# A change to a kernel

A Trainium2 kernel in Tile. Each change is traced through the code before it is run; then its result is given, and at the end why.

## The inputs

From the reference program:

~~~python
D_MODEL = 1024
BATCH = 1
SEQ = 512
DEPTH = 1
CHUNK = 64
N_MEM = 256
HEAD_DIM = 64
FOX_HEADS = 8
CHUNK_HEADS = 8
FOX_WIDTH = FOX_HEADS * HEAD_DIM
CHUNK_WIDTH = CHUNK_HEADS * HEAD_DIM
IN_COLS = 3 * FOX_WIDTH + FOX_HEADS + 3 * CHUNK_WIDTH
Q_BLOCK = 128
LEFT_CHUNKS = 8
REL_CLIP = 128
NUM_REL = CHUNK + REL_CLIP
MEM_HEADS = 4
MEM_HEAD_DIM = D_MODEL // MEM_HEADS
D_FF = -(-8 * D_MODEL // 768) * 256
EPS = 1e-6
NEG_INF = -1e30
kernel_name = "hybrid_fox_chunkrel_memxattn_block"
_drawn_inputs = setup_inputs
def setup_inputs(seed: int = 0) -> dict:
    key = jax.random.key(seed)
    ks = jax.random.split(key, 24)
    def nrm(k, shape, scale):
        return scale * jax.random.normal(k, shape, jnp.float32)
    def gain(k, n):
        return 1.0 + nrm(k, (DEPTH, n), 0.05)
    s_d = D_MODEL ** -0.5
    w_in = jnp.concatenate([
        nrm(ks[0], (DEPTH, D_MODEL, 3 * FOX_WIDTH), s_d),
        nrm(ks[1], (DEPTH, D_MODEL, FOX_HEADS), 0.1 * s_d),
        nrm(ks[2], (DEPTH, D_MODEL, 3 * CHUNK_WIDTH), s_d),
    ], axis=-1)
    b_fgate = jnp.linspace(3.0, 7.0, FOX_HEADS)[None, :] + nrm(ks[3], (DEPTH, FOX_HEADS), 0.3)
    return {
        "x": jax.random.normal(ks[4], (BATCH, SEQ, D_MODEL), jnp.float32),
        "mem": jax.random.normal(ks[5], (BATCH, N_MEM, D_MODEL), jnp.float32),
        "g_mix_pre": gain(ks[6], D_MODEL),
        "w_in": w_in,
        "b_fgate": b_fgate,
        "rel_bias": nrm(ks[7], (DEPTH, CHUNK_HEADS, NUM_REL), 0.5),
        "g_fox_out": gain(ks[8], FOX_WIDTH),
        "g_chunk_out": gain(ks[9], CHUNK_WIDTH),
        "w_out": nrm(ks[10], (DEPTH, D_MODEL, D_MODEL), s_d),
        "g_mix_post": gain(ks[11], D_MODEL),
        "g_mem_pre": gain(ks[12], D_MODEL),
        "g_mem_kv": gain(ks[13], D_MODEL),
        "w_mem_q": nrm(ks[14], (DEPTH, D_MODEL, D_MODEL), s_d),
        "w_mem_kv": nrm(ks[15], (DEPTH, D_MODEL, 2 * D_MODEL), s_d),
        "w_mem_o": nrm(ks[16], (DEPTH, D_MODEL, D_MODEL), s_d),
        "g_mem_post": gain(ks[17], D_MODEL),
        "g_ffn_pre": gain(ks[18], D_MODEL),
        "w_gate_up": nrm(ks[19], (DEPTH, D_MODEL, 2 * D_FF), s_d),
        "w_down": nrm(ks[20], (DEPTH, D_FF, D_MODEL), D_FF ** -0.5),
        "g_ffn_post": gain(ks[21], D_MODEL),
    }
def setup_inputs(seed=0):
    import zlib
    import numpy as np
    out = dict(_drawn_inputs(seed))
    spreads = {}
    factors = {}
    for name, (base, spread) in spreads.items():
        noise = np.random.default_rng([zlib.crc32(name.encode()), seed]).standard_normal(out[name].shape)
        drawn = base * np.exp(spread * noise) if base else spread * noise
        out[name] = __import__('jax').numpy.asarray(drawn.astype(out[name].dtype))
    for name, factor in factors.items():
        out[name] = (out[name] * factor).astype(out[name].dtype)
    return out
~~~

## The kernel

This version passes the check below. Parts that the changes do not touch are left out, as marked.

~~~python
from contextlib import ExitStack, contextmanager
import concourse.bass as bass
import concourse.tile as tile
from concourse import mybir
from concourse._compat import with_exitstack
from concourse.masks import make_identity
F32 = mybir.dt.float32
F32R = mybir.dt.float32r
AF = mybir.ActivationFunctionType
ALU = mybir.AluOpType
AX = mybir.AxisListType
P = 128
SEQ = 512
D = 1024
NT = SEQ // P
KB = D // P
FF = 2816
FB = FF // P
NMEM = 256
EPS = 1e-6
NEG = -1e30
BIG = 3.0e38
PTS = 384
PTW = 3 * PTS + 512
G_MIX, G_MEMQ, G_MEMKV, G_FFN, G_FOX, G_CHK, B_F = 0, 8, 16, 24, 32, 36, 40
NG = 48
AS_WEIGHTS, AS_MOVING = 16, 48
# ... lines 28 to 47 left out
):
    nc = tc.nc
    act, dve, pool, pe = nc.scalar, nc.vector, nc.gpsimd, nc.tensor
    cst = ctx.enter_context(tc.tile_pool(name="cst", bufs=1))
    wp = ctx.enter_context(tc.tile_pool(name="wp", bufs=2))
    big = ctx.enter_context(tc.tile_pool(name="big", bufs=1))
    ps = ctx.enter_context(tc.tile_pool(name="ps", bufs=1, space=bass.MemoryType.PSUM))
    BANKS = {"a": 3, "s": 2, "t": 2, "o": 1}
    serial = [0]
    def bank(tag):
        serial[0] += 1
        return ps.tile([P, 512], F32, tag=tag, name=f"ps_{tag}{serial[0]}", bufs=BANKS[tag])
    def f32(ap):
        return ap.bitcast(F32)
    rrow = cst.tile([P, SEQ], F32, tag="rrow", name="rrow")
    still = rrow[:, :P]
    dve.memset(still, 0.0)
    ident = cst.tile([P, P], F32, tag="ident", name="ident")
    make_identity(nc, ident)
    ones = cst.tile([P, 1], F32, tag="ones", name="ones")
    dve.memset(ones, 1.0)
    mhalf = cst.tile([P, NT], F32, tag="mhalf", name="mhalf")
    dve.memset(mhalf, -0.5)
    gn = cst.tile([P, NG], F32, tag="gn", name="gn")
    mix_ms = cst.tile([P, 3, NT], F32, tag="mix_ms", name="mix_ms")
    mix_rs = cst.tile([P, NT], F32, tag="mix_rs", name="mix_rs")
    big.tile([P, 80], F32, tag="pad", name="pad_big")
    def gcol(c):
        return gn[:, c : c + 1]
    def small(n, name):
        serial[0] += 1
        return cst.tile([P, n], F32, tag="small" if n <= NT else "wide", name=f"{name}{serial[0]}", bufs=24 if n <= NT else 4)
    @contextmanager
    def later(n):
        tc.cur_priority += n
        try:
            yield
        finally:
            tc.cur_priority -= n
    units = []
    loaded = []
    def load_unit(w, k0, nkb, c0, ncol, dst=None, skip=0):
        u = len(loaded)
        if dst is None:
            def place(name):
                flat = wp.tile([P, KB * 256 + 48], F32R, tag=name, name=f"{name}{u}", bufs=2)
                return flat[:, skip : skip + nkb * ncol].rearrange("p (k n) -> p k n", k=nkb)
# ... lines 95 to 99 left out
        for n in [min(step, nkb - k) for k in range(0, nkb, step)]:
            raw = wp.tile([P, n, ncol], F32, tag="raw", name=f"raw{u}_{j}", bufs=3)
# ... lines 102 to 108 left out
            j += n
        loaded.append((hi, lo))
    used = [0]
    def unit(ahead=1):
        n = used[0]
        used[0] += 1
        while len(loaded) < min(n + 1 + ahead, len(units)):
            load_unit(*units[len(loaded)])
        return loaded[n]
    WHOLE, IN_STEP = (slice(None),), (slice(0, P), slice(P, 256))
    def mm3(dst, sh, sl, mh, ml, first, last, parts=WHOLE):
        pe.matmul(dst, sh, mh, start=first, stop=False)
        pe.matmul(dst, sh, ml, start=False, stop=False)
        for to in parts:
            pe.matmul(dst[:, to], sl, mh[:, to], start=False, stop=last)
    def rstd_of(ms, n, name, r=None):
        r = small(n, name) if r is None else r
        dve.tensor_scalar(out=r, in0=ms, scalar1=EPS, scalar2=None, op0=ALU.add)
        pool.tensor_tensor(out=r, in0=r, in1=mhalf[:, :n], op=ALU.pow)
        return r
    def pre_stats(s, xs, on_act=False):
        ms = small(1, "ms")
        act.activation(xs, s, AF.Square, scale=1.0 / 32.0, accum_out=ms)
        r = rstd_of(ms, 1, "rs")
        if on_act:
            act.activation(xs, s, AF.Copy, scale=r)
        else:
            dve.tensor_scalar(out=xs, in0=s, scalar1=r, scalar2=None, op0=ALU.mult)
    def pre_turn(scaled, gc, dst, full=None):
        n = len(scaled)
        w = n * P
        for k in range(0, KB, 2):
            tp = bank("t")
            for kk in range(2):
                for j in range(n):
                    pe.transpose(
                        tp[:, kk * w + j * P : kk * w + (j + 1) * P],
                        scaled[j][:, (k + kk) * P : (k + kk + 1) * P],
                        ident,
                    )
            for kk in range(2):
                c = gc + k + kk
                h, l = dst(k + kk)
                v = tp[:, kk * w : (kk + 1) * w]
                act.activation(h, v, AF.Copy, scale=gcol(c))
                if full is not None:
                    dve.tensor_scalar(out=full(k + kk), in0=v, scalar1=gcol(c), scalar2=None, op0=ALU.mult)
                    continue
                dve.scalar_tensor_tensor(
                    out=l,
                    in0=v,
                    scalar=gcol(c),
                    in1=f32(h),
                    op0=ALU.mult,
                    op1=ALU.subtract,
                )
    def bcast(g):
        return bass.AP(g.tensor, g.offset, [[0, P], [1, D]])
    def post_norm(y, gb, junk, xin, xout):
        ms = small(1, "pms")
        act.activation(junk, y, AF.Square, scale=1.0 / 32.0, accum_out=ms)
        r = rstd_of(ms, 1, "prs")
        dve.tensor_tensor(out=y, in0=y, in1=gb, op=ALU.mult)
        dve.scalar_tensor_tensor(
            out=xout, in0=y, scalar=r, in1=xin, op0=ALU.mult, op1=ALU.add
        )
    fox_order = (1, 0)
    for side in range(2):
        for g in fox_order if side == 0 else (0, 1):
            c = (0, 1544)[side] + 256 * g
            n = 264 if (side, g) == (0, 1) else 256
            units += [(w_in, 0, KB, c + 1024, n, None, AS_MOVING), (w_in, 0, KB, c, 256), (w_in, 0, KB, c + 512, 256)]
    del units[3], units[0]
    units += [(w_out, 0, 4, 0, 512), (w_out, 0, 4, 512, 512)]
# ... lines 183 to 195 left out
    hTh = big.tile([P, KB, SEQ], F32R, tag="sA", name="hTh")
    hTl = big.tile([P, KB, SEQ], F32R, tag="sB", name="hTl")
    ox = ctx.enter_context(tc.tile_pool(name="ox", bufs=1))
    with tc.tile_pool(name="mix", bufs=1, reuse_waits="tile") as bp:
        xt = ox.tile([P, KB, SEQ], F32, tag="x1", name="xt")
        xs = ox.tile([P, KB, SEQ], F32, tag="x2", name="xs")
        nc.scalar.dma_start(gn, gains)
        warm = small(1, "warm")
        act.activation(warm, ones, AF.Square)
        acc0 = [bank(tag) for tag in ("s", "s", "a", "o")]
        acc1 = [bank("a"), bank("a")]
        warmed = bank("t")
        for j in range(10):
            pe.matmul(warmed[:, :P], still, still, start=True, stop=True)
        def load_x(k, n):
            nc.sync.dma_start(xt[:, k : k + n, :], x_t[k * P : (k + n) * P, :].rearrange("(k p) n -> p k n", p=P))
        def load_v(k, n):
            raw = wp.tile([P, n, 520], F32, tag="raw", name=f"rawv{k}", bufs=3)
            nc.sync.dma_start(raw, w_in[k * P : (k + n) * P, 1024:1544].rearrange("(k p) n -> p k n", p=P))
            return raw
        def feature_rstd(sq, blocks, n, name):
            ss = bank("t")
            for t in range(n):
                for k in blocks:
                    pe.matmul(
                        ss[:, t : t + 1], sq[:, k, t * P : (t + 1) * P], ones,
                        start=k == blocks[0], stop=k == blocks[-1],
                    )
            return rstd_of(ss[:, :n], n, name)
        def spread(r, n):
            rb = bank("t")
            for t in range(n):
                pe.matmul(
                    rb[:, t * P : (t + 1) * P], r[:, t : t + 1].to_broadcast([P, P]), ident, start=True, stop=True
                )
            return rb[:, : n * P]
        vhi, vlo = (
            [[wp.tile([P, KB, 264], F32R, tag=tag, name=f"v{tag}264", bufs=2)]]
            + [[bp.tile([P, 4, 256], F32R, tag=own, name=f"v{tag}256_{j}", bufs=3) for j in range(2)]]
            for tag, own in (("hi", "T"), ("lo", "Q"))
        )
        def at_block(parts, k, n=1):
            each = KB // len(parts)
            return parts[k // each][:, k % each : k % each + n, :]
        halves = (slice(256, 520), slice(0, 256))
        def v_weights(raw, k, n):
            for j, cs in enumerate(halves):
                h = at_block(vhi[j], k, n)
                if k == 0:
                    dve.tensor_copy(h, raw[:, :, cs])
                else:
                    act.copy(h, raw[:, :, cs])
            for j, cs in enumerate(halves):
                dve.tensor_tensor(
                    out=at_block(vlo[j], k, n), in0=raw[:, :, cs], in1=f32(at_block(vhi[j], k, n)), op=ALU.subtract
                )
        def x_block(k):
            act.activation(hTh[:, k, :], xt[:, k, :], AF.Copy, scale=gcol(G_MIX + k))
            dve.scalar_tensor_tensor(
                out=hTl[:, k, :], in0=xt[:, k, :], scalar=gcol(G_MIX + k), in1=f32(hTh[:, k, :]),
                op0=ALU.mult, op1=ALU.subtract,
            )
        def squares(k):
            act.activation(xs[:, k : k + 2, :], xt[:, k : k + 2, :], AF.Square, scale=1.0 / 32.0)
        def add_squares(k, other):
            a = xs[:, k : k + 2, :]
            dve.tensor_tensor(out=a, in0=a, in1=xs[:, other : other + 2, :], op=ALU.add)
        def v_products(k):
            for t in range(NT):
                ts = slice(t * P, (t + 1) * P)
                mm3(acc0[t][:, :264], hTh[:, k, ts], hTl[:, k, ts], vhi[0][0][:, k, :], vlo[0][0][:, k, :], k == 0, k == KB - 1)
            for t in range(NT):
                ts = slice(t * P, (t + 1) * P)
                mm3(
                    acc1[t // 2][:, (t % 2) * 256 : (t % 2 + 1) * 256], hTh[:, k, ts], hTl[:, k, ts],
                    at_block(vhi[1], k)[:, 0, :], at_block(vlo[1], k)[:, 0, :], k == 0 and t % 2 == 0, k == KB - 1 and t % 2 == 1,
                )
        load_x(0, 1)
        raws = {0: load_v(0, 1)}
        load_x(1, 1)
        raws[1] = load_v(1, 1)
        load_x(2, 2)
        raws[2] = load_v(2, 2)
        load_x(4, 2)
        load_x(6, 2)
        for k, n in ((0, 1), (1, 1), (2, 2), (4, 2), (6, 2)):
            if k not in raws:
                raws[k] = load_v(k, n)
            for j in range(k, k + n):
                x_block(j)
            v_weights(raws[k], k, n)
            if k:
                squares(k if k > 1 else 0)
            if k in (2, 6):
                add_squares(k - 2, k)
            if k == 6:
                add_squares(0, 4)
                dve.tensor_tensor(out=xs[:, 0, :], in0=xs[:, 0, :], in1=xs[:, 1, :], op=ALU.add)
            for j in range(k, k + n):
                v_products(j)
                if j == 6:
                    rcol = feature_rstd(xs, range(1), NT, "rx")
        act.copy(rrow, spread(rcol, NT))
        def v_tile(name):
            return bp.tile([P, NT, 4, 128], F32R, tag="V", name=f"V{name}", bufs=2)
        def raw_v(v, t, a, r):
            a4 = a.rearrange("p (h d) -> p h d", h=4)
            act.activation(v[:, t, :, 0:64], a4, AF.Copy, scale=r)
            dve.scalar_tensor_tensor(
                out=v[:, t, :, 64:128], in0=a4, scalar=r, in1=f32(v[:, t, :, 0:64]),
                op0=ALU.mult, op1=ALU.subtract,
            )
        z = cst.tile([P, NT, 8], F32, tag="z", name="z")
        first_v = [v_tile("01"), v_tile("00")]
        for t in range(NT):
            r = rcol[:, t : t + 1]
            raw_v(first_v[0], t, acc0[t][:, :256], r)
            dve.scalar_tensor_tensor(
                out=z[:, t, :], in0=acc0[t][:, 256:264], scalar=r, in1=gn[:, B_F : B_F + 8],
                op0=ALU.mult, op1=ALU.add,
            )
        for t in range(NT):
            raw_v(first_v[1], t, acc1[t // 2][:, (t % 2) * 256 : (t % 2 + 1) * 256], rcol[:, t : t + 1])
        pts = []
        for b in range(2):
            ph = bp.tile([P, PTW], F32R, tag=f"pth{b}", name=f"pth{b}")
            pl = bp.tile([P, PTW], F32R, tag=f"ptl{b}", name=f"ptl{b}")
            zs = slice(3 * PTS + 256, 3 * PTS + 384)
            pool.memset(f32(ph[:, zs]), 0.0)
            pool.memset(f32(pl[:, zs]), 0.0)
            pts.append((ph, pl))
        def span(t, i):
            if i == 0:
                return t[:, 0:P].rearrange("p (k c) -> p k c", k=1)
            a = t[:, i * P : i * P + PTS * i + P]
            return bass.AP(a.tensor, a.offset, [list(a.ap[0]), [PTS, i + 1], [1, P]])
        def proj_blocks(finish):
            hi, lo = unit()
            for b in range(2):
                acc = bank("a")
                cs = slice(b * P, (b + 1) * P)
                for k in range(KB):
                    mm3(acc, hi[:, k, cs], lo[:, k, cs], hTh[:, k, :], hTl[:, k, :], k == 0, k == KB - 1)
                scaled = bp.tile([P, SEQ], F32, tag="qk", name="qk", bufs=2)
                dve.tensor_tensor(out=scaled, in0=acc, in1=rrow, op=ALU.mult)
                finish(b, scaled)
        H0, H1 = slice(0, 64), slice(64, 128)
        klz, nkl = [], [0]
        for b in range(3):
            l = bp.tile([P, 2, SEQ], F32R, tag=f"L{b}", name=f"L{b}")
            zeros = pool if b == 0 else dve
            zeros.memset(f32(l[H1, 0, :]), 0.0)
            zeros.memset(f32(l[H0, 1, :]), 0.0)
            klz.append(l)
        def group_proj(name):
            q, kt, kl = [], [], []
            if first_v:
                v = first_v.pop(0)
            else:
                v = v_tile(name)
                hi, lo = unit()
                for t in range(NT):
                    ts = slice(t * P, (t + 1) * P)
                    if t % 2 == 0:
                        acc = bank("a")
                    a = acc[:, (t % 2) * 256 : (t % 2 + 1) * 256]
                    for k in range(KB):
                        mm3(a, hTh[:, k, ts], hTl[:, k, ts], hi[:, k, :], lo[:, k, :], k == 0, k == KB - 1)
                    raw_v(v, t, a, rcol[:, t : t + 1])
            def fin_q(b, acc):
                t = bp.tile([P, 2, SEQ], F32R, tag="Q", name=f"Q{name}{b}", bufs=3)
                for h, own, other in ((0, H0, H1), (1, H1, H0)):
                    act.activation(t[own, h, :], acc[own, :], AF.Copy, scale=0.125)
                    dve.scalar_tensor_tensor(
                        out=t[other, h, :],
                        in0=acc[own, :],
                        scalar=0.125,
                        in1=f32(t[own, h, :]),
                        op0=ALU.mult,
                        op1=ALU.subtract,
                    )
                q.append(t)
            def fin_k(b, acc):
                t = bp.tile([P, 2, SEQ], F32R, tag="T", name=f"T{name}{b}", bufs=3)
                l = klz[nkl[0] % len(klz)]
                nkl[0] += 1
                for h, own, other in ((0, H0, H1), (1, H1, H0)):
                    act.copy(t[own, h, :], acc[own, :])
                    dve.tensor_tensor(
                        out=l[own, h, :], in0=acc[own, :], in1=f32(t[own, h, :]), op=ALU.subtract
                    )
                    act.copy(t[other, h, :], acc[own, :])
                kt.append(t)
                kl.append(l)
            proj_blocks(fin_q)
            proj_blocks(fin_k)
            return q, kt, kl, v
        def forget_gate():
            def tmp(name):
                return small(NT * 8, name)
            z2 = z.rearrange("p t h -> p (t h)")
            e, u, d = tmp("fe"), tmp("fu"), tmp("fd")
            act.activation(e, z2, AF.Abs)
            act.activation(e, e, AF.Exp, scale=-1.0)
            dve.tensor_scalar(out=u, in0=e, scalar1=1.0, scalar2=None, op0=ALU.add)
            dve.tensor_scalar(out=d, in0=u, scalar1=-1.0, scalar2=None, op0=ALU.add)
# ... lines 402 to 409 left out
            for t in range(NT):
                pe.transpose(tz[0:8, t * P : (t + 1) * P], z[:, t, :], ident)
            zero = bp.tile([P, SEQ], F32, tag="P", name="fzero", bufs=3)[0:8, :]
            pool.memset(zero, 0.0)
            c = bp.tile([P, SEQ], F32, tag="P", name="fc", bufs=3)[0:8, :]
            dve.tensor_tensor_scan(out=c, data0=tz[0:8, :], data1=zero, initial=0.0, op0=ALU.add, op1=ALU.add)
            c40 = bp.tile([P, SEQ], F32R, tag="c40", name="c40")
# ... lines 417 to 419 left out
            sel = cst.tile([P, 8], F32R, tag="sel", name="sel")
# ... lines 421 to 429 left out
            ct = cst.tile([P, NT, 8], F32, tag="ct", name="ct")
            tp = bank("t")
            for t in range(NT):
                pe.transpose(tp[:, t * 8 : (t + 1) * 8], c[:, t * P : (t + 1) * P], ident[0:8, 0:8])
            dve.tensor_copy(ct, tp[:, : NT * 8].rearrange("p (t h) -> p t h", t=NT))
            return c40, sel, ct
        def fox_bias(h, c40, sel, ct):
            acc = bank("s")
            pe.matmul(acc, sel[:, h : h + 1].to_broadcast([P, P]), c40, start=True, stop=True)
            tiles = []
            for i in range(NT):
                n = (i + 1) * P
                t = bp.tile([P, SEQ], F32, tag="bi", name=f"fb{h}_{i}", bufs=4)
# ... lines 443 to 454 left out
        def chunk_bias(h):
            t = bp.tile([P, SEQ], F32, tag="bi", name=f"cb{h}", bufs=4)
            nc.sync.dma_start(t, rel[h])
            pool.memset(t[0:64, SEQ - 64 : SEQ], NEG)
            return [t[:, SEQ - (i + 1) * P :] for i in range(NT)]
        nhead = [0]
        def head(q, kt, kl, v, vh, h, bias, o):
            ph, pl = pts[nhead[0] % 2]
            nhead[0] += 1
            own, other = ((H0, H1), (H1, H0))[h]
            for i in range(NT):
                n = (i + 1) * P
                w = max(n, 256)
                ts = slice(i * P, n)
                s = bank("s")
                pe.matmul(s[:, :w], q[:, h, ts], kt[:, h, :w], start=True, stop=False)
                pe.matmul(s[:, :w], q[:, h, ts], kl[:, h, :w], start=False, stop=True)
                p = bp.tile([P, SEQ], F32, tag="P", name=f"p{nhead[0]}_{i}", bufs=3)
                nm, sm, rs = small(1, "nm"), small(1, "sm"), small(1, "rc")
                dve.tensor_tensor_reduce(
                    out=p[:, :n],
                    in0=s[:, :n],
                    in1=bias[i],
                    scale=-1.0,
                    scalar=BIG,
                    op0=ALU.add,
                    op1=ALU.min,
                    accum_out=nm,
                )
                act.activation(p[:, :n], p[:, :n], AF.Exp, bias=nm, scale=-1.0, accum_out=sm)
                dve.reciprocal(rs, sm)
                dve.tensor_scalar(out=p[:, :n], in0=p[:, :n], scalar1=rs, scalar2=None, op0=ALU.mult)
                tp = bank("t")
                for k in range(i + 1):
                    pe.transpose(tp[:, k * P : (k + 1) * P], p[:, k * P : (k + 1) * P], ident)
                t3 = tp[:, :n].rearrange("p (k c) -> p k c", c=P)
                act.copy(span(ph, i), t3)
                dve.tensor_tensor(out=span(pl, i), in0=t3, in1=f32(span(ph, i)), op=ALU.subtract)
            with later(100):
                acc = bank("o")
                for k in range(NT):
                    a = min(k * P, SEQ - 256)
                    for m in (ph, pl):
                        pe.matmul(
                            acc[:, a:],
                            v[:, k, vh, :],
# ... lines 501 to 504 left out
                tmp = bp.tile([P, SEQ], F32, tag="ot", name=f"ot{nhead[0]}", bufs=1)
                act.copy(tmp[own, :], acc[other, :])
                dve.tensor_tensor(out=o[own, :], in0=acc[own, :], in1=tmp[own, :], op=ALU.add)
        def pair_out(o, gc, oh, ol, sq, first, total):
            act.activation(oh, o, AF.Copy, scale=gcol(gc))
            dve.scalar_tensor_tensor(
                out=ol, in0=o, scalar=gcol(gc), in1=f32(oh), op0=ALU.mult, op1=ALU.subtract
            )
            if first:
                pool.tensor_tensor(out=sq, in0=o, in1=o, op=ALU.mult)
            else:
                pool.tensor_tensor(out=o, in0=o, in1=o, op=ALU.mult)
                pool.tensor_tensor(out=total, in0=sq, in1=o, op=ALU.add)
        def group_rs(sq, name):
            ss = bank("t")
            for t in range(NT):
                pe.matmul(ss[:, t : t + 1], sq[:, t * P : (t + 1) * P], ones, start=True, stop=True)
            ms = small(NT, "gms")
            dve.tensor_scalar(
                out=ms, in0=ss[:, :NT], scalar1=1.0 / 512.0, scalar2=None, op0=ALU.mult
            )
            return rstd_of(ms, NT, name)
        def mem_norm():
            mrow = spread(feature_rstd(msq, range(2), 2, "rm"), 2)
            for k in range(KB):
                dve.scalar_tensor_tensor(
                    out=mm[:, k, :], in0=mm[:, k, :], scalar=gcol(G_MEMKV + k), in1=mrow, op0=ALU.mult, op1=ALU.mult
                )
            act.copy(mT[:, 0], mm)
            dve.tensor_tensor(out=mT[:, 1], in0=mm, in1=f32(mT[:, 0]), op=ALU.subtract)
# ... lines 535 to 540 left out
        for n, (side, g) in enumerate(order):
            with later(-20):
                q, kt, kl, v = group_proj(f"{side}{g}")
            if n == 3:
                mT = big.tile([P, 2, KB, NMEM], F32R, tag="sB", name="mT")
                mm = bp.tile([P, KB, NMEM], F32, tag="V", name="mm", bufs=2)
                nc.gpsimd.dma_start(mm, mem_t.rearrange("(k p) n -> p k n", p=P))
                msq = bp.tile([P, 4, NMEM], F32, tag="T", name="msq", bufs=3)
                for k in range(0, KB, 2):
                    b = msq[:, 2 * (k > 0) : 2 * (k > 0) + 2, :]
                    act.activation(b, mm[:, k : k + 2, :], AF.Square, scale=1.0 / 32.0)
                    if k:
                        pool.tensor_tensor(out=msq[:, 0:2, :], in0=msq[:, 0:2, :], in1=b, op=ALU.add)
            if n == 0:
                gate = forget_gate()
                oh = ox.tile([P, 8, SEQ], F32R, tag="x1", name="oh")
                ol = ox.tile([P, 8, SEQ], F32R, tag="x2", name="ol")
            if n % 2 == 0:
                sqs.append(bp.tile([P, SEQ], F32, tag="sq", name=f"sq{side}", bufs=1))
# ... lines 560 to 562 left out
            for b in range(2):
                pr = 2 * g + b
                o = bp.tile([P, SEQ], F32, tag="o", name=f"o{side}{pr}", bufs=2)
# ... lines 566 to 579 left out
        mix = big.tile([P, NT, D], F32, tag="sA", name="mix")
# ... lines 581 to 592 left out
    with tc.tile_pool(name="cross", bufs=1, reuse_waits="tile") as cp:
        vm = cp.tile([P, 2 * 2 * D + 64], F32R, tag="vm", name="vm")
        vm = vm[:, : 2 * 2 * D].rearrange("p (s t n) -> p s t n", s=2, t=2)
        pt = cp.tile([P, 2 * 2 * SEQ + 64], F32R, tag="pt", name="pt")
        pt = pt[:, : 2 * 2 * SEQ].rearrange("p (s k n) -> p s k n", s=2, k=2)
        up_lo = cp.tile([P, 2176], F32R, tag="up", name="up_lo")
        gb = cp.tile([P, D], F32, tag="xp", name="gb", bufs=2)
        junk = cp.tile([P, D], F32, tag="xp", name="junk", bufs=2)
        kT = cp.tile([P, 2 * KB * NMEM + 64], F32R, tag="kT", name="kT")
        kT = kT[:, AS_MOVING : AS_MOVING + 2 * KB * NMEM].rearrange("p (s k n) -> p s k n", s=2, k=KB)
        hh_ = cp.tile([P, KB * SEQ + 64], F32R, tag="hh", name="hTh2")
        hh_ = hh_[:, : KB * SEQ].rearrange("p (k n) -> p k n", k=KB)
        def quarter(name, dtype=F32R):
            serial[0] += 1
            return cp.tile([P, 1024], dtype, tag="q", name=f"{name}{serial[0]}", bufs=8)
# ... lines 608 to 654 left out
        hl_ = ox.tile([P, KB, SEQ], F32R, tag="x2", name="hTl2")
        qq = ox.tile([P, 2, 2, 2, SEQ], F32R, tag="x1", name="qq")
        def turn(pair):
            cs = slice(pair * 256, (pair + 1) * 256)
            pre_turn(
                [mix[:, 2 * pair + j, :] for j in range(2)], G_MEMQ, lambda k: (hh_[:, k, cs], hl_[:, k, cs])
            )
            for t in (2 * pair, 2 * pair + 1):
                act.activation(
                    junk, mix[:, t, :], AF.Square, scale=1.0 / 32.0, accum_out=mix_ms[:, 2, t : t + 1]
                )
# ... lines 666 to 688 left out
        for h in range(4):
# ... lines 690 to 701 left out
            p = cp.tile([P, NT, NMEM], F32, tag="xp", name=f"xp{h}", bufs=2)
# ... lines 703 to 751 left out
        y = big.tile([P, NT, D], F32, tag="sB", name="y")
        gb2 = cp.tile([P, D], F32, tag="xp", name="gb2", bufs=2)
        junk2 = cp.tile([P, D], F32, tag="xp", name="junk2", bufs=2)
        nc.gpsimd.dma_start(gb2, bcast(g_mem_post))
        wo_tiles.append(
            (
                cp.tile([P, KB, 512], F32R, tag="hh", name="woh"),
                cp.tile([P, KB, 512], F32R, tag="kT", name="wol"),
            )
        )
        gate_w = cp.tile([P, 2 * 2 * D + 64], F32R, tag="vm", name="gate_w")
        up_hi = cp.tile([P, 2 * 2 * SEQ + 64], F32R, tag="pt", name="up_hi")
        for tile_, at in ((gate_w, 0), (gate_w, 2048), (up_hi, 0), (up_lo, 0)):
# ... lines 765 to 771 left out
        bt = [
            ox.tile([P, 2, 2, 4, 256], F32R, tag="x1", name="b1"),
            ox.tile([P, 2, 2, 4, 256], F32R, tag="x2", name="b2"),
# ... lines 775 to 805 left out
        ring_hi = cp.tile([P, 4160], F32R, tag="kT", name="ring_hi")
        ring_lo = cp.tile([P, 4160], F32R, tag="hh", name="ring_lo")
        sums = big.tile([P, 2, 4, 4, P], F32, tag="sB", name="sums")
        raws, places = [0], []
        def load_raw(w, k0, nkb, c0, ncol):
            raws[0] += 1
            if places and w is w_gate_up:
                raw = places[raws[0] % len(places)].rearrange("p (k n) -> p k n", k=nkb)
            else:
                raw = wp.tile([P, nkb, ncol], F32, tag="raw", name=f"fraw{raws[0]}", bufs=3)
            nc.sync.dma_start(
                raw, w[k0 * P : (k0 + nkb) * P, c0 : c0 + ncol].rearrange("(k p) n -> p k n", p=P)
            )
            return raw
        def split(at, src, shape):
            n = 1
            for d in shape.values():
                n *= d
            names = " ".join(shape)
            h, l = (
                r[:, at : at + n].rearrange(f"p ({names}) -> p {names}", **shape) for r in (ring_hi, ring_lo)
            )
            return h, l
        def fill_from(at, shape, src, order=None):
            def fill():
                h, l = split(at, None, shape)
                h2, l2 = (a.rearrange(order) for a in (h, l)) if order else (h, l)
                v = src()
                act.copy(h2, v)
                dve.tensor_tensor(out=l2, in0=v, in1=f32(h2), op=ALU.subtract)
                return h, l
            return fill
        ONE, PAIR = dict(k=4, n=P), dict(c=2, k=4, n=P)
        AT_U, AT_21, AT_43 = (AS_WEIGHTS + 1024 * i for i in (1, 2, 3))
        raw_of, ring = {}, {}
        def column(n):
            return (n % 2) * FF + (n // 2) * 256
        def load_block(n):
            raw_of[n] = [load_raw(w_gate_up, k0, 4, column(n), 256) for k0 in (0, 4)]
        def sum_of(n, i):
            return sums[:, n % 2, i]
        def sums_21(n):
            lower, upper = raw_of[n]
            s2, s1 = sum_of(n, 0), sum_of(n, 1)
            dve.tensor_tensor(out=s1, in0=lower[:, :, P:], in1=upper[:, :, P:], op=ALU.add)
            dve.tensor_tensor(out=s2, in0=s1, in1=lower[:, :, :P], op=ALU.add)
        def sums_34(n):
            lower, upper = raw_of[n]
            dve.tensor_tensor(out=sum_of(n, 3), in0=lower[:, :, :P], in1=lower[:, :, P:], op=ALU.add)
            dve.tensor_tensor(out=sum_of(n + 1, 2), in0=sum_of(n, 0), in1=upper[:, :, :P], op=ALU.add)
        def fill_l0(n):
            ring[n, "l0"] = fill_from(AS_WEIGHTS + 512 * (n % 2), ONE, lambda: raw_of[n][0][:, :, :P])()
        def fill_u(n):
            ring[n, "u"] = fill_from(AT_U, PAIR, lambda: raw_of[n][1], "p c k n -> p k c n")()
        def fill_21(n):
            ring[n, "21"] = fill_from(AT_21, PAIR, lambda: sums[:, n % 2, 0:2])()
        def fill_43(n):
            if n == SEVENS[0]:
                ring[n, "3"] = fill_from(AT_43, ONE, lambda: sum_of(n, 3))()
                return
            h, l = fill_from(AT_43, PAIR, lambda: sums[:, n % 2, 2:4])()
            ring[n - 1, "4"], ring[n, "3"] = (h[:, 0], l[:, 0]), (h[:, 1], l[:, 1])
        def fill_last(n):
            ring[n, "4"] = fill_from(AT_21, ONE, lambda: sum_of(n + 1, 2))()
        def fill_eight(n):
            for k0, at in ((0, AT_21), (1, AT_43)):
                ring[n, k0] = fill_from(at, dict(k=4, n=256), lambda: raw_of[n][k0])()
        SEVENS = range(3, FB)
        items, held = [], []
        def item(at, size, fill):
            items.append((at, at + size, fill))
        SEVEN = (4, 5, 6, 7, 8)
        DOWN = ((0, 1, 2, 3, 4, 5, 6, 7, 8, 9, 10), (0, 4, 5, 6, 7, 8, 1, 2, 3, 9, 10))
        dslot = [0]
        def down_slot():
            dslot[0] += 1
            return 1024 * ((dslot[0] - 1) % 4)
        def seven_down(i, half):
            held = []
            def blocks():
                raw = load_raw(w_down, 2 * i, 2, half * 512, 512).rearrange("p k (m n) -> p (k m) n", m=2)
                held.append(raw)
                return raw
            def direct(at):
                h, l = split(at, None, dict(c=3, n=256))
                raw = blocks()
                for d, a in ((slice(0, 1), slice(0, 1)), (slice(1, 3), slice(2, 4))):
                    act.copy(h[:, d], raw[:, a])
                    dve.tensor_tensor(out=l[:, d], in0=raw[:, a], in1=f32(h[:, d]), op=ALU.subtract)
                return h, l
            def sums_of():
                w = held[0]
                dve.tensor_tensor(out=w[:, 0:2], in0=w[:, 1:4:2], in1=w[:, 0:2], op=ALU.subtract)
                dve.tensor_tensor(out=w[:, 3], in0=w[:, 3], in1=w[:, 0], op=ALU.subtract)
                dve.tensor_tensor(out=w[:, 2], in0=w[:, 2], in1=w[:, 3], op=ALU.subtract)
                return w
# ... lines 902 to 916 left out
        def take(n=1):
            first = taken[0]
            taken[0] += n
            while len(ready) < len(items):
                i = len(ready)
                a, b, fill = items[i]
                if any(j >= first and a < items[j][1] and items[j][0] < b for j in range(max(0, i - 8), i)):
                    break
                if any(a < d and c < b for c, d in held):
                    break
                ready.append(fill())
            return ready[first : first + n]
# ... lines 929 to 935 left out
        places += [wp.tile([P, 1024], F32, tag="raw", name=f"place{i}", bufs=3) for i in range(3)]
        G = cp.tile([P, 2, 2, 256], F32, tag="xp", name="G", bufs=2)
        U = cp.tile([P, 2, 2, 256], F32, tag="xp", name="U", bufs=2)
        gh, gl, gf = {}, {}, []
        def hidden(u):
            if u == 0:
                return G
            if u == 10:
                return U.rearrange("p t b n -> p b t n")
            if u in (1, 8):
                tag, size = {1: ("vm", 4160), 8: ("pt", 2112)}[u]
                gf.append(cp.tile([P, size], F32, tag=tag, name=f"gf{u}"))
            at = (u % 4 if u < 8 else u % 2) * 1024
            return gf[-1][:, at : at + 1024].rearrange("p (b t n) -> p b t n", b=2, t=2)
        def keep(u, dst):
# ... lines 951 to 953 left out
            if u == 10:
                last = cp.tile([P, 2176], F32R, tag="up", name="g10")[:, :2048]
# ... lines 956 to 966 left out
        gf_views = {}
        def halves(a):
            return a.rearrange("p (t n) -> p t n", t=2)
        b11, b21, b12, b22 = bt[0][:, 0], bt[0][:, 1], bt[1][:, 0], bt[1][:, 1]
        t1, t2, t3, t4 = (
            wp.tile([P, 2, 4, 256], F32R, tag=tag, name=f"t{tag}", bufs=2) for tag in ("hi", "hi", "lo", "lo")
        )
        def put(t, f):
            act.copy(t[:, 0], f)
            dve.tensor_tensor(out=t[:, 1], in0=f, in1=f32(t[:, 0]), op=ALU.subtract)
# ... lines 977 to 985 left out
        for pair in range(2):
            ns = slice(pair * 256, (pair + 1) * 256)
            for b in range(2):
                cs = slice(b * P, (b + 1) * P)
                for acc, (wh_, wl_) in zip(accs[b], first_ffn):
                    for k in range(KB):
# ... lines 992 to 995 left out
                        )
        def product(dst, w, b, first=True, last=True, parts=WHOLE, more=False):
            for k in range(4):
                if k:
                    parts = WHOLE
                pe.matmul(dst, w[0][:, k, :], b[:, 0, k, :], start=first and k == 0, stop=False, skip_group_check=more)
                pe.matmul(dst, w[0][:, k, :], b[:, 1, k, :], start=False, stop=False, skip_group_check=more)
                for to in parts:
                    pe.matmul(
                        dst[:, to], w[1][:, k, :], b[:, 0, k, to], start=False, stop=last and k == 3,
                        skip_group_check=more,
                    )
        left, right = slice(0, 256), slice(256, 512)
        def gate_eight(m, acc):
            act.activation(G[:, :, m], halves(acc), AF.Silu)
        def eight(n, done, parts):
            accs = [bank("a"), bank("o")]
            for half, bs in enumerate(((b11, b12), (b21, b22))):
# ... lines 1014 to 1027 left out
        more_room = cp.tile([P, 2176], F32, tag="up", name="more_room")
        places += [more_room[:, i * 1024 : (i + 1) * 1024] for i in range(2)]
        raws[0] = 2
        load_block(4)
        def twice(a):
            return bass.AP(a.tensor, a.offset, [list(a.ap[0]), [0, 2], list(a.ap[-1])])
        gate_early = rrow.rearrange("p (c n) -> p c n", c=2)
        blocks = {}
        class Seven:
            def __init__(self, n):
                self.n, self.u, self.gate = n, n // 2, n % 2 == 0
                self.O = G if self.gate else U
                self.early = gate_early if self.gate else U[:, :, 0]
                self.dst = None if self.gate else hidden(self.u)
                self.x, self.p45, self.p2 = (bank(tag) for tag in ("t", "s", "a"))
                self.u3 = cp.tile([P, 256], F32, tag="v", name="v", bufs=2)
            def p1(self):
                parts = IN_STEP if self.gate and self.u in (2, 4, 6, 8, 10) else WHOLE
                product(self.x[:, left], ring[self.n, "l0"], b11, parts=parts, more=True)
            def copy_early(self, i):
                act.copy(self.early[:, i], self.x[:, left])
            def copy_u3(self):
                act.copy(self.u3, self.x[:, left])
            def p24(self):
                h, l = ring[self.n, "u"]
                product(self.p2[:, left], (h[:, 0], l[:, 0]), b21)
                product(self.p45[:, left], (h[:, 1], l[:, 1]), t4, more=True)
            def p6(self):
                h, l = ring[self.n, "21"]
                product(self.x[:, left], (h[:, 0], l[:, 0]), t2, first=False, more=True)
            def p5(self):
                h, l = ring[self.n, "21"]
                product(self.p45[:, right], (h[:, 1], l[:, 1]), t1, first=False, more=True)
            def p3(self):
                product(self.p45[:, right], ring[self.n, "4"], b22, first=False, more=True)
            def p7(self):
                product(self.x[:, left], ring[self.n, "3"], t3, first=False, more=True)
            def op1(self):
                dve.tensor_tensor(out=self.O[:, :, 1], in0=halves(self.p45), in1=twice(self.u3), op=ALU.add)
            def op2(self):
                dve.tensor_tensor(out=self.O[:, 0, 0], in0=self.p2[:, left], in1=self.early[:, 0], op=ALU.add)
                dve.tensor_tensor(out=self.O[:, 1, 0], in0=self.p45[:, right], in1=self.early[:, 1], op=ALU.add)
            def silu(self, m):
                act.activation(G[:, :, m], G[:, :, m], AF.Silu, scale=(1.0, -1.0)[m])
            def mult(self, m):
                if m == 0:
                    dve.tensor_tensor(out=self.dst[:, 0], in0=G[:, :, 0], in1=U[:, :, 0], op=ALU.mult)
                else:
                    dve.scalar_tensor_tensor(
                        out=self.dst[:, 1], in0=G[:, :, 1], scalar=-1.0, in1=U[:, :, 1], op0=ALU.mult, op1=ALU.mult
                    )
# ... lines 1079 to 1137 left out
        def room(p, tag, n, bufs=1):
            t = p.tile([P, n + 16], F32R, tag=tag, name=f"late{tag}", bufs=bufs)
            return t[:, 16 : 16 + n].rearrange("p (c n) -> p c n", n=256)
# ... lines 1141 to 1147 left out
            def put(d, a):
                act.copy(h[:, d], f[:, a])
                dve.tensor_tensor(out=l[:, d], in0=f[:, a], in1=f32(h[:, d]), op=ALU.subtract)
# ... lines 1151 to 1157 left out
        def late(u, flat):
            h, l = (flat[:, i * 1024 : (i + 1) * 1024] for i in range(2))
            act.copy(h, gf_views[u])
            dve.tensor_tensor(out=l, in0=gf_views[u], in1=f32(h), op=ALU.subtract)
            for b in range(2):
                gh[2 * u + b] = h[:, b * 512 : (b + 1) * 512]
                gl[2 * u + b] = l[:, b * 512 : (b + 1) * 512]
        yd = big.tile([P, NT, D], F32, tag="sB", name="yd")
        def finish_rows(t, r):
            pool.tensor_tensor(out=r, in0=r, in1=mhalf[:, :1], op=ALU.pow)
            for hf in range(2):
                c2 = slice(hf * 512, (hf + 1) * 512)
                dve.scalar_tensor_tensor(
                    out=yd[:, t, c2], in0=(yd[:, t, c2], gained)[hf], scalar=r, in1=xr[:, t, c2],
                    op0=ALU.mult, op1=ALU.add,
                )
                nc.sync.dma_start(out[t * P : (t + 1) * P, c2], yd[:, t, c2])
        ss0 = small(NT, "fss0")
        for half, tail in enumerate((2, 3)):
# ... lines 1177 to 1181 left out
            cuts = []
            def mm(bank_, to, lhs, rhs, end=False):
                first = id(bank_) not in begun
                begun.add(id(bank_))
                if not cuts:
                    mm3(bank_[:, to], lhs[0], lhs[1], rhs[0], rhs[1], first, end)
                    return
                cut, dst = cuts.pop(), bank_[:, to]
                pe.matmul(dst, lhs[0], rhs[0], start=first, stop=False)
                pe.matmul(dst, lhs[0], rhs[1], start=False, stop=False)
                for part in (slice(0, cut), slice(cut, to.stop - to.start)):
                    pe.matmul(dst[:, part], lhs[1], rhs[0][:, part], start=False, stop=end)
            def down(t, i, w, end=False, parts=(slice(0, 512),), dst=None):
                ts = slice(t * P, (t + 1) * P)
                dst = accs[t] if dst is None else dst
                for to in parts:
                    for j in range(2):
                        k = 2 * i + j
                        mm(
                            dst, to, (gh[k][:, ts], gl[k][:, ts]), (w[0][:, j, to], w[1][:, j, to]),
                            end and j == 1 and to is parts[-1],
                        )
            def block(dst, u, a, w, c, end=False):
                for n in range(2):
                    to = slice(n * 256, (n + 1) * 256)
                    b = dst
                    if isinstance(dst, tuple):
                        b, to = accs[dst[0] + n], (left, right)[dst[1]]
                    lhs = [x[:, a, n * P : (n + 1) * P] for x in late7[u]]
                    mm(b, to, lhs, (w[0][:, c], w[1][:, c]), end and n == 1)
            def seven_products(u, last):
                (w,) = take()
                block(p1, u, 0, w, 0, last)
                block((0, 0), u, 1, w, 1)
                block((0, 1), u, 5, w, 2)
                (w,) = take()
                block(p5, u, 6, w, 0, last)
                block(p7, u, 4, w, 1, last)
                block(p6, u, 3, w, 3, last)
                block((2, 0), u, 2, w, 2)
            def gather():
                lt, rt = slice(c0, c0 + 256), slice(c0 + 256, c0 + 512)
                a, b = slice(0, 2), slice(2, 4)
                act.copy(yd[:, a, lt], halves(p1))
                for out_, p, x in (
                    (yd[:, a, rt], p6, yd[:, a, lt]),
                    (yd[:, b, lt], p7, yd[:, a, rt]),
                    (yd[:, b, rt], p5, yd[:, b, lt]),
                    (yd[:, a, rt], p5, yd[:, a, rt]),
                ):
                    dve.tensor_tensor(out=out_, in0=halves(p), in1=x, op=ALU.add)
            body = DOWN[half][: FB // 2 - tail]
            for i in body:
                if i in SEVEN:
# ... lines 1236 to 1238 left out
                    if half == 0 and i == SEVEN[0]:
                        spare = cp.tile([P, 4160], F32R, tag="vm", name="latev")
                        copied = cp.tile([P, 1024], F32, tag="xp", name="f8", bufs=2)
# ... lines 1242 to 1245 left out
                        lows = cp.tile([P, 2112], F32R, tag="pt", name="latep")[:, AS_WEIGHTS:]
# ... lines 1247 to 1250 left out
                        gb3 = cp.tile([P, D], F32, tag="xp", name="gb3", bufs=2)
                        spare3 = cp.tile([P, D], F32, tag="xp", name="spare3", bufs=2)
# ... lines 1253 to 1303 left out
_WEIGHTS = ["w_out", "w_mem_q", "w_mem_kv", "w_mem_o", "w_gate_up", "w_down"]
def kernel(**inputs):
# ... lines 1306 to 1310 left out
    def col(name):
        v = _np.asarray(inputs[name])[0]
        return _np.ascontiguousarray(v.reshape(-1, P).T)
    rb = _np.asarray(inputs["rel_bias"])[0]
    row = _np.concatenate(
        [_np.repeat(rb[:, 191:], 384, 1), rb[:, 190::-1], _np.repeat(rb[:, :1], 64, 1)], 1
    )
# ... lines 1318 to 1340 left out
    for i, a in enumerate(arrs):
        a = _np.ascontiguousarray(a)
        feeds[f"in_{i}_dram"] = a
        args.append(
            nc.dram_tensor(f"in_{i}_dram", a.shape, _mybir.dt.from_np(a.dtype), kind="ExternalInput").ap()
        )
    args.append(nc.dram_tensor("out_0_dram", (SEQ, D), _mybir.dt.float32, kind="ExternalOutput").ap())
# ... lines 1348 to 1352 left out
~~~

## The check

Each version is built for the chip and then run in the instruction-level simulator with its race detector on. The run must end, and the outputs must be finite and agree with the reference within bounds. A version can fail by a data race, a semaphore race, a deadlock, NaN or inf, wrong values, a read of memory that it has not written, or a refusal by the build. The simulator fills memory that was never written with NaN and refuses most reads of bytes that still belong to an earlier tile. Tile gives a tile its slot at its first write; tiles of one tag take their slots in the order in which the code first writes them, while other ready work may be reordered; a deadlock over slots is found when the kernel is built. The race detector takes semaphore waits and drains, with what follows from them, as order. Queue order serves between TensorE's matmuls and transposes, except in the row-tile case below; on another engine it does not order a compute instruction's write after an earlier compute instruction's read, whatever the distance. It also counts as data races, when nothing orders them, two engines on one PSUM bank and 32-partition quadrant, reads included; two matmuls from different row tiles of one tiling mode into one bank and quadrant; and two Pool instructions in which different Q7 cores both read or both write the same 16 partitions, the cores being counted from each operand's start partition. A wait on an engine's compute instruction covers its earlier compute instructions. Most reads of SBUF or PSUM bytes last written under another tensor's name are refused, padding included.

## Change 1, to the kernel above

~~~diff
--- before.py
+++ after.py
@@ -467,7 +467,8 @@
                 w = max(n, 256)
                 ts = slice(i * P, n)
                 s = bank("s")
-                pe.matmul(s[:, :w], q[:, h, ts], kt[:, h, :w], start=True, stop=False)
+                pe.matmul(s[:, :w], q[own, h, ts], kt[own, h, :w], start=True, stop=False)
+                pe.matmul(s[:, :w], q[other, h, ts], kt[other, h, :w], start=False, stop=False)
                 pe.matmul(s[:, :w], q[:, h, ts], kl[:, h, :w], start=False, stop=True)
                 p = bp.tile([P, SEQ], F32, tag="P", name=f"p{nhead[0]}_{i}", bufs=3)
                 nm, sm, rs = small(1, "nm"), small(1, "sm"), small(1, "rc")
~~~

### Trace

1. The diff has one hunk, in `head`. The matmul `pe.matmul(s[:, :w], q[:, h, ts], kt[:, h, :w], start=True, stop=False)` over 128 contraction rows becomes two matmuls. One takes `q[own, h, ts]` with `kt[own, h, :w]` and `start=True`. The other takes `q[other, h, ts]` with `kt[other, h, :w]` and `start=False`. The `kl` matmul with `stop=True` stays. Touched: SBUF tiles of tags "Q" and "T", PSUM tag "s" (2 banks), 64-row slices H0 and H1. No pool, tag, tile size or explicit semaphore changes.

2. Names: `own, other = ((H0, H1), (H1, H0))[h]` stands before the loop in `head`, so both exist. `h` is 0 or 1, since it also indexes dimension 1 of a [P, 2, SEQ] tile. H0 is partitions 0 to 63 and H1 is 64 to 127.

3. Shapes: i=0 gives n=128, w=256, ts=0:128. The stationary operand is [64, 128], the moving one [64, 256], the output [128, 256] fp32, 1 KiB. i=2 gives w=384. i=3 gives w=512, ts=384:512, output 2 KiB, exactly one bank. Start partitions 0 and 64 are legal row-tile starts, and both operands of each matmul start at the same partition. Both operands remain F32R with the same free widths as before. No printed rule makes this a refusal.

4. Are the values still right? `fin_q` writes `t[own, h, :]` as the rounded value times 0.125 and `t[other, h, :]` as its remainder. `fin_k` writes `act.copy(t[own, h, :], acc[own, :])` and `act.copy(t[other, h, :], acc[own, :])`. The sum over 128 rows equals own rows plus other rows, so the sum of two 64-row products is the same apart from rounding order. Both halves are written under the same tile names before `head`. Nothing unwritten is read.

5. Accumulation bits: the first matmul clears the bank over all four quadrants of its 128 output partitions and sets the bits of columns 0 to w-1. The second has `start=False` on the same columns and adds, if it lands after the first. The third adds too. In issue order the group is sound.

6. Does issue order suffice between the two new matmuls? With h=0 the first uses contraction partitions 0 to 63, the row tile at row 0. The second uses 64 to 127, the row tile at row 64. Both have 64 rows and 128 output columns, so they share one tiling mode. With h=1 the two swap: row 64 first, then row 0. In both cases the row groups differ.

7. Both outputs are `s[:, :w]`: the same bank, the same 128 partitions, all four quadrants, 256 to 512 fp32 columns. The Trainium skill's PSUM page says that two TensorE writes from different row tiles of one tiling mode into one bank and quadrant raise the collision error at 4 or more fp32 columns. Its TensorE page says matmuls on different row groups run concurrently, starting about 4 ns apart. Completing in program order does not keep their write streams apart.

8. Is there any wait between them? Both are consecutive `pe.matmul` calls with no reader of `s` between. Tile gives two TensorE instructions only queue order, and that does not cover different row tiles. The first reader is `dve.tensor_tensor_reduce` on `s[:, :n]`, after the third matmul. The two "s" banks do not help, since both writes go to one tile. Another instruction might be scheduled between the pair, but no wait on the first matmul's completion follows from that. The check lists this pair as a data race.

9. The `kl` matmul spans 128 rows, so it is in a different tiling mode from the pair and adds nothing certain. The previous trip's `kl` matmul goes to another "s" tile.

10. Slots: no tile is allocated or first written differently, the two added instructions' reads finish before the `kl` matmul's, and the releases of "Q", "T" and "s" depend on the same later accesses. No new cycle of waits appears. Semaphores stay generated by Tile, with no hand-written count to upset.

11. Weighing: values, bounds, widths and slots close. The fault is the unsynchronised pair of row tiles at rows 0 and 64 writing one bank and quadrant, met at the first head's i=0 and repeated on every trip. It needs no particular schedule. A build refusal of 64-row F32R operands is a small remainder. The forecast is a data race on PSUM.

Verdict before the run: it fails with a data race (chance of passing: 4 in 100).

### Result

The version failed with a data race.

~~~text
PsumBankConflict: PSUM bank conflict (core 0): PE WRITE(ps_s22_649) and the earlier PE WRITE(ps_s22_649) both use PSUM bank 1, partitions 0-31, and nothing orders them: the earlier instruction is PE instruction #339 and engine PE is only synchronized with PE instructions through #319. PSUM collision: two Tensor Engine matmuls from different row tiles (stationary operands at SBUF partitions 0 and 64, tiling mode 64x128) write the same PSUM bank quadrant (partitions 0-127 and 0-127) without ordering. The PE array runs different row tiles of one tiling mode concurrently; on trn2 this is NRT error 1004 (PSUM_COLLISION) at 4 or more fp32 columns per matmul and silently wrong sums at 1-2 columns.
Prior Instruction I-650 :  PE Matmult out=[dt.float32@ps_s22_649_set:[[512, 128], [1, 256]]] in=[dt.float32r@T010_544_set:[[1024, 64], [1, 256]], dt.float32r@Q010_470_set:[[1024, 64], [1, 128]]] start_tensor_calc=True stop_tensor_calc=False tile_size=(64, 128) tile_position=(0, 0) 
Current Instruction I-651 :  PE Matmult out=[dt.float32@ps_s22_649_set:[[512, 128], [1, 256]]] in=[dt.float32r@T010_544_set+65536:[[1024, 64], [1, 256]], dt.float32r@Q010_470_set+65536:[[1024, 64], [1, 128]]] start_tensor_calc=False stop_tensor_calc=False tile_size=(64, 128) tile_position=(64, 0) 
~~~

## Trying a fix

Step 8 found this fault: `ps_s22_649` is the tile `s`; I-650 (`own`, row 0) and I-651 (`other`, row 64) write all its quadrants in bank 1, and PE is synchronized only through #319. The `other` product needs its own bank; "t" supplies one, and VectorE can fold it into the bias.

~~~diff
--- before.py
+++ after.py
@@ -469,12 +469,14 @@
                 s = bank("s")
                 pe.matmul(s[:, :w], q[own, h, ts], kt[own, h, :w], start=True, stop=False)
-                pe.matmul(s[:, :w], q[other, h, ts], kt[other, h, :w], start=False, stop=False)
+                s2 = bank("t")
+                pe.matmul(s2[:, :w], q[other, h, ts], kt[other, h, :w], start=True, stop=True)
                 pe.matmul(s[:, :w], q[:, h, ts], kl[:, h, :w], start=False, stop=True)
                 p = bp.tile([P, SEQ], F32, tag="P", name=f"p{nhead[0]}_{i}", bufs=3)
                 nm, sm, rs = small(1, "nm"), small(1, "sm"), small(1, "rc")
+                dve.tensor_tensor(out=p[:, :n], in0=s2[:, :n], in1=bias[i], op=ALU.add)
                 dve.tensor_tensor_reduce(
                     out=p[:, :n],
                     in0=s[:, :n],
-                    in1=bias[i],
+                    in1=p[:, :n],
                     scale=-1.0,
                     scalar=BIG,
~~~

The two row tiles now write different banks, and a bank is reused only after VectorE has read it. The total stays at 8 banks. Each VectorE instruction has one PSUM input, and the sum of three products and bias is regrouped only by rounding. The main risk is tag "t": `s2` joins `tp` in two slots, beside users in left-out lines. Each `s2` is released before its `tp` needs data, so a cycle is unlikely. Chance of passing: 86 in 100.

The patched version passed the check.

The run confirms that a separate bank for the `other` product clears the race and keeps the outputs within bounds; the patched version was not run on a chip. The patch cures the fault and keeps the split. It takes one more "t" slot and adds one VectorE instruction per trip. The statement that the `other` product "needs its own bank" is too strict: a wait on the first matmul's completion would also order the pair.

## Why change 1 failed

The deciding rule is that queue order does not separate two TensorE writes from different row tiles of one tiling mode into one bank and quadrant. It stands in the check, in the message and in the Trainium skill's PSUM page. Before the change both score matmuls spanned all 128 contraction rows, so there was no second row tile and queue order served.

The fault is one that a chip can meet: that page reports error 1004 measured for such writes at 4 or more fp32 columns per matmul.

The trace in hindsight. The forecast was right, and steps 6 to 8 decided it. The first result settles the doubt left in step 11: 64-row F32R operands were built and reached the simulator.

The equality of sums in step 4 was not tested by the failing run, which stopped first. The patched version adds the same two half products and the `kl` product, through two banks, and its outputs agreed with the reference. Step 10 speaks of the slots of the failing version, whose build ended; the patched version adds a "t" tile per trip, and its build met no deadlock either. Step 10 is wrong about tag "T": in the printed code the `kl` matmul reads `kl` and not `kt`, so the release of a "T" tile depends on the new matmuls themselves and not on an unchanged later access.

To carry over. When two matmuls run in different row tiles of one tiling mode, as after a split by contraction rows, check whether both write the same bank and quadrant without a completion wait between them; `start`/`stop` flags and queue order do not protect that pair.
